# Transformer trunk: gated linear attention, pooling, spatial gating, convolutional feed-forward

A Trainium2 kernel in Tile, and a series of changes to it. Each change is traced through the code, then its result is given.

The kernel runs a trunk over 18 tiles of 128 tokens. In a first stage, `post1` forms decayed queries and keys, chunk states and local attention outputs and stores the queries, states and outputs in DRAM tiles such as `d_q`, `d_e` and `d_o`. A second stage reloads them per group in `SUPERS`: `gate2` and `sgu2` write the high and low parts `mh` and `ml`, and `out2` projects them, adds the residual and stores `d_x`, with `stat2` giving the norm factors `r2`. The feed-forward stage prepares `BLOCKS` through `hprep` or `bmake`, forms gated products in `ffn1` and projects them in `ffn2`, using high and low operand splits in the matmuls. `Pipe` objects emit generator steps on ticks between matmuls, the tensor engine is scheduled manually, and Tile derives the semaphores and slot waits from the tile accesses.

## The inputs

The reference program's inputs, by name, type and shape:

~~~text
x_prompt: float32 [1, 256, 1024]
x_sample: float32 [1, 2048, 1024]
norm1_g: float32 [1, 1024]
w_in: float32 [1, 1024, 2336]
gla_gate_w2: float32 [1, 2, 16, 256]
gla_gate_b: float32 [1, 2, 256]
gla_norm_g: float32 [1, 512]
sgu_ln_g: float32 [1, 256]
sgu_ln_b: float32 [1, 256]
sgu_w: float32 [1, 4, 128, 128]
sgu_b: float32 [1, 4, 128]
pool_w: float32 [1, 4, 64, 64]
pool_scale: float32 [1, 256]
w_o: float32 [1, 1024, 1024]
norm2_g: float32 [1, 1024]
w_ffn_in: float32 [1, 1024, 5632]
conv_w: float32 [1, 3, 2816]
conv_b: float32 [1, 2816]
w_ffn_out: float32 [1, 2816, 1024]
norm_f: float32 [1024]
~~~

## The kernel

This version passes the check below. Parts that the changes do not touch are left out, as marked.

~~~python
import heapq
from contextlib import ExitStack
import numpy as np
import concourse.bass as bass
import concourse.tile as tile
from concourse import mybir
from concourse._compat import with_exitstack
F32 = mybir.dt.float32
F32R = mybir.dt.float32r
U8 = mybir.dt.uint8
AF = mybir.ActivationFunctionType
ALU = mybir.AluOpType
PSUM = bass.MemoryType.PSUM
DRAM = bass.MemoryType.DRAM
P = 128
D = 1024
KD = D // P
S_SAMPLE = 2048
S_PROMPT = 256
T = S_SAMPLE + S_PROMPT
NT = T // P
DFF = 2816
NJ = DFF // P
EPS = 1e-6
W1C = 1312
W2C = 1024
NRAW = 4
NAO = 4
NR = 8
ND = 6
NT1 = 6
NRG = 2
NX = 4
AB = dict(acc=2, sq=1, hh=2, rb=1)
HG = 6
PG = 1
HW1 = 656
NVX = 2
TX = (4, 0, 3, 1)
PA = 8
S2 = (8, 2, 1)
FG = (6, 3, 4, 8, 2, 1)
FF = (4, 2, 4, 3, 2, 0)
# ... lines 44 to 47 left out
HP = (5, 3, 3, 3)
XG = 30
BORDER = ((0, 2, 13), (1, 2, 16), (2, 2, 19), (3, 2, 22), (0, 0, 42), (0, 1, 45), (1, 0, 48), (1, 1, 52),
          (2, 0, 56), (2, 1, 60), (3, 0, 64), (3, 1, 68), (0, 3, 78), (1, 3, 82), (2, 3, 86), (3, 3, 90))
BM = (12, 9, 1, 6, 3)
MAN = ("DVE", "Activation", "Pool", "SP")
G1 = (0, 512, 896, 1312)
PARTS = (3, 3, 3, 3, 3, 3, 4)
NU = max(PARTS)
NUT = 8
CW = 388
C_ID = 0
C_TF = 128
C_TB = 256
C_MF = 384
C_MB = 512
C_IW = 640
C_EL = 642
C_ER = 658
C_N = 674
V_G1 = 0
V_SO = 8
V_G2 = 16
V_NF = 24
V_SB = 32
V_CW = 36
V_CB = V_CW + 3 * NJ
V_N = V_CB + NJ
CH = 384
BLOCKS = [
# ... lines 78 to 81 left out
SUPERS = (((13, 3),), ((9, 4),), ((6, 3),), ((2, 4),), ((0, 2), (16, 2)))
EARLY = 2
NAMES = ("A11", "S1", "S2", "S3", "S4", "A12", "A22")
class Pipe:
    def __init__(self):
        self.pos, self.n, self.heap = 0, 0, []
    def add(self, gen, delay=0):
        self.n += 1
        heapq.heappush(self.heap, (self.pos + delay, self.n, gen))
    def step(self):
# ... lines 92 to 96 left out
        heapq.heappush(self.heap, (max(at, self.pos) + d, n, gen))
    def tick(self):
        self.pos += 1
        while self.heap and self.heap[0][0] <= self.pos:
            self.step()
    def flush(self):
        while self.heap:
            self.step()
@with_exitstack
def trunk(ctx: ExitStack, tc: tile.TileContext, xT, wa, wb, gw2, gb, rows, wsT, plw, wo, w1, w2, vec, cst, yT):
    nc = tc.nc
    V, SC, GP, TE, SY = nc.vector, nc.scalar, nc.gpsimd, nc.tensor, nc.sync
    const = ctx.enter_context(tc.tile_pool(name="const", bufs=1))
    psp = ctx.enter_context(tc.tile_pool(name="psp", bufs=1, space=PSUM))
    dr = ctx.enter_context(tc.tile_pool(name="dr", bufs=1, space=DRAM))
    ctx.enter_context(tc.manual_schedule(engines={mybir.EngineType.PE}))
    def ps(name):
        return psp.tile([P, 512], F32, tag="ps", name=name, bufs=5)
    def pmt(name):
        return psp.tile([P, 512], F32, tag="pm", name=name, bufs=3)
    def rawt(name):
        return rawp.tile([P, 1024], F32, tag="raw", name=name)
    d_q = [dr.tile([P, 512], F32, name=f"dq{i}") for i in range(NT)]
    d_o = [dr.tile([P, 512], F32, name=f"do{i}") for i in range(NT)]
    d_e = [dr.tile([P, 512], F32, name=f"de{i}") for i in range(NT)]
    d_c = [dr.tile([P, 2, 2, P], F32, name=f"dc{i}") for i in range(NT)]
    d_w = [dr.tile([P, KD, P], F32, name=f"dw{c}") for c in range(KD)]
    tiles_of = [[i for s, n in runs for i in range(s, s + n)] for runs in SUPERS]
    d_x = [dr.tile([P, KD, len(ts) * P], F32, name=f"dx{u}") for u, ts in enumerate(tiles_of)]
    d_h = [dr.tile([P, KD, len(ts) * P], F32, name=f"dh{u}") for u, ts in enumerate(tiles_of[:EARLY])]
    d_b = {(b, kk): dr.tile([P, 7, CW], F32, name=f"db{b}_{kk}") for b in range(1, len(BLOCKS)) for kk in range(4)}
    vc = const.tile([P, V_N], F32, name="vc")
    ident = const.tile([P, P], F32, name="ident")
    ones = const.tile([P, P], F32, name="ones")
    V.memset(ones, 1.0)
    mhalf = const.tile([P, 8], F32, name="mhalf")
    V.memset(mhalf, -0.5)
    rr = const.tile([P, NT], F32, name="rr")
    rh = const.tile([P, NT], F32, name="rh")
    cc = const.tile([P, NT, 4], F32, name="cc")
    r2 = const.tile([P, NT], F32, name="r2")
    def split(hi, lo, src, scale=None, eng=None):
        if scale is None:
            SC.activation(hi, src, AF.Copy)
            (eng or V).tensor_tensor(out=lo, in0=src, in1=hi.bitcast(F32), op=ALU.subtract)
        else:
            SC.activation(hi, src, AF.Copy, scale=scale)
            V.scalar_tensor_tensor(out=lo, in0=src, scalar=scale, in1=hi.bitcast(F32),
                                   op0=ALU.mult, op1=ALU.subtract)
    def mm3(out, lh, ll, rhs_h, rhs_l, first, last):
        TE.matmul(out, lh, rhs_h, start=first, stop=False)
        TE.matmul(out, lh, rhs_l, start=False, stop=False)
        TE.matmul(out, ll, rhs_h, start=False, stop=last)
# ... lines 150 to 154 left out
    def pool(name, bufs, side=None):
        return tc.alloc_tile_pool(name=name, bufs=bufs, side=side, reuse_waits="tile")
    rawp = pool("rawp", NRAW)
    swp = pool("swp", 1)
    cs = swp.tile([P, C_N], F32, name="cs")
    tri = swp.tile([P, 2, P], F32R, name="tri")
    msk = swp.tile([P, 2, P], U8, name="msk")
    xpool = pool("xpool", 2)
    vx = pool("vx", 1)
    vk = [vx.tile([P, 2, W2C], F32R, name=f"vk{k}") for k in range(NVX)]
# ... lines 165 to 175 left out
    if True:
# ... lines 177 to 180 left out
        wh = [wp.tile([P, 2, W1C], F32R, name=f"wk{k}") for k in range(KD)]
        XW = 16 + P
        PAD = 8
        xs, post = {}, {}
        def load1(i):
            xt = xpool.tile([P, KD, P], F32, tag="xt", name="xt")
            SY.dma_start(out=xt, in_=xT[i])
            xs[i] = [xt]
        def prep1(i):
            xt = xs[i][0]
            xh = xpool.tile([P, KD, P], F32R, tag="xh", name="xh")
            xl = xpool.tile([P, KD, P], F32R, tag="xl", name="xl")
# ... lines 193 to 199 left out
            sq = sp.tile([P, KD, P], F32, tag="sq", name="sq", bufs=1)
# ... lines 201 to 205 left out
        xt = xpool.tile([P, KD, P], F32, tag="xt", name="xt")
# ... lines 207 to 232 left out
        zw = sp.tile([98, 512], F32R, name="zw", bufs=1)
        SC.activation(zw, zr[:, 0:512], AF.Copy)
        V.tensor_tensor(out=zw[32:64], in0=zr[32:64, 0:512], in1=zw[32:64].bitcast(F32), op=ALU.subtract)
        zl = sp.tile([98, 512], F32R, tag="qd", name="zl", bufs=1)
        V.tensor_tensor(out=zl[96:98], in0=zr[96:98, 0:512], in1=zw[96:98].bitcast(F32), op=ALU.subtract)
        SY.dma_start(out=zw[97:98].bitcast(F32), in_=zl[97:98].bitcast(F32))
        pw = sp.tile([P, 2, P], F32, name="pw", bufs=1)
        SY.dma_start(out=pw, in_=plw)
        NZ = 1
        af = [sp.tile([P, 512], F32, name=f"af{i}", bufs=1) for i in range(NZ)]
        ab = [sp.tile([P, 512], F32, name=f"ab{i}", bufs=1) for i in range(NZ)]
        for t_ in af + ab:
            GP.memset(t_, 0.0)
        lrs = [sp.tile([98, P], F32R, name=f"lrs{i}", bufs=1) for i in range(NZ)]
        for t_ in lrs:
            GP.memset(t_[96:98].bitcast(F32), 1.0)
        def stat1(i):
            pss = ps("pss")
            TE.matmul(pss[:, 0:1], xs[i][2][:, 0], ones[:, 0:1], start=True, stop=True)
            ms = sp.tile([P, 1], F32, tag="ms", name="ms")
# ... lines 253 to 258 left out
        def main1(tiles):
            p1 = {i: sp.tile([P, W1C], F32, tag="p1", name="p1", bufs=3) for i in tiles}
# ... lines 261 to 292 left out
        def post1(i, p1):
            first_of = i in (0, 16)
            last_of = i in (15, 17)
            qv = p1[:, 0:256].rearrange("p (h e d) -> p h e d", h=4, e=1)
            kv = p1[:, 256:512].rearrange("p (h e d) -> p h e d", h=4, e=1)
            vv = p1[:, 512:1024].rearrange("p (h d) -> p h d", h=4)
            lr3 = sp.tile([P, 3, 32], F32, tag="lr3", name="lr3", bufs=1)
# ... lines 300 to 304 left out
            ls = lrs[i % NZ]
            SC.activation(ls[0:96], pt[0:96, 0:P], AF.Copy)
            V.tensor_tensor(out=ls[64:96], in0=pt[64:96, 0:P], in1=ls[64:96].bitcast(F32), op=ALU.subtract)
            xp = sp.tile([P, 2, 2 * PAD + P], F32, tag="xp", name="xp", bufs=3)
            SC.activation(xp[:, :, PAD:PAD + P], pt[:, P:3 * P].rearrange("p (b t) -> p b t", b=2), AF.Copy)
            if last_of:
                pipe.add(pools(i, xp), PA)
            yield 4
            pz = ps("pz")
            TE.matmul(pz, ls, zw, start=True, stop=True)
            e1 = sp.tile([P, 512], F32, tag="e1", name="e1", bufs=1)
            SC.activation(e1, pz, AF.Abs)
            SC.activation(e1, e1, AF.Exp, scale=-1.0)
            SC.activation(e1, e1, AF.Ln, bias=1.0)
            la = sp.tile([P, 512], F32, tag="la", name="la", bufs=1)
            V.scalar_tensor_tensor(out=la, in0=pz, scalar=0.0, in1=e1, op0=ALU.min, op1=ALU.subtract)
            lah = sp.tile([P, 512], F32R, tag="lah", name="lah", bufs=1)
            lal = sp.tile([P, 512], F32R, tag="lal", name="lal", bufs=1)
            split(lah, lal, la)
            yield 9
            pg = ps("pg")
            pgv = v4(pg)
            for e in range(2):
                for n, lx in enumerate((lah, lal)):
                    TE.matmul(pgv[:, :, e], tri[:, e], v4(lx)[:, :, e], start=(n == 0), stop=(n == 1),
                              skip_group_check=True)
            pd = ps("pd")
            for h in range(4):
                TE.transpose(pd[:, h * P:(h + 1) * P], la[:, h * P:(h + 1) * P], ident)
            qd = sp.tile([P, 512], F32, tag="qd", name="qd", bufs=1)
            kd = sp.tile([P, 512], F32, tag="kd", name="kd", bufs=1)
            SC.activation(qd, pg, AF.Exp)
            SC.activation(kd, pg, AF.Exp, scale=-1.0)
            ee = sp.tile([P, 4, 2], F32, tag="ee", name="ee")
            V.tensor_reduce(out=ee.rearrange("p h c -> p (h c)"), in_=pd.rearrange("p (a t) -> p a t", t=64),
                            axis=mybir.AxisListType.X, op=ALU.add)
            SC.activation(ee, ee, AF.Exp, scale=1.0 / 16.0)
            for e in range(2):
                V.scalar_tensor_tensor(out=v4(qd)[:, :, e], in0=qv[:, :, 0], scalar=0.125, in1=v4(qd)[:, :, e],
                                       op0=ALU.mult, op1=ALU.mult)
            V.tensor_tensor(out=v4(kd), in0=kv.to_broadcast([P, 4, 2, 64]), in1=v4(kd), op=ALU.mult)
            if not first_of:
                V.tensor_tensor(out=cc[:, i - 1], in0=state["ee"][:, :, 1], in1=ee[:, :, 0], op=ALU.mult)
            state["ee"] = ee
            yield 6
            ptq, ptk = ps("ptq"), ps("ptk")
            for h in range(4):
                TE.transpose(ptq[:, h * P:(h + 1) * P], qd[:, h * P:(h + 1) * P], ident)
            for h in range(4):
                TE.transpose(ptk[:, h * P:(h + 1) * P], kd[:, h * P:(h + 1) * P], ident)
            qT = sp.tile([P, 512], F32, tag="qT", name="qT")
            kT = sp.tile([P, 512], F32, tag="kT", name="kT", bufs=1)
            SC.activation(qT, ptq, AF.Copy)
            V.tensor_copy(kT, ptk)
            GP.dma_start(out=d_q[i], in_=qT)
            pu = ps("pu")
            for h in range(4):
                TE.matmul(pu[:, h * P:(h + 1) * P], kd[:, h * P:(h + 1) * P], vv[:, h], start=True, stop=True)
            nx = None
            if not last_of:
                nx = sp.tile([P, 512], F32, tag="sx", name="sx")
            if first_of:
                SC.activation(nx[0:64], pu[0:64], AF.Copy)
            else:
                sx = state["sx"]
                SC.activation(sx[64:128], pu[64:128], AF.Copy)
                V.tensor_tensor(out=h4(sx), in0=h4(sx), in1=cc[:, i - 1].rearrange("p (h e) -> p h e", e=1).to_broadcast([P, 4, P]),
                                op=ALU.mult)
                GP.dma_start(out=d_e[i - 1], in_=sx)
                if nx is not None:
                    V.tensor_tensor(out=nx[0:64], in0=pu[0:64], in1=sx[0:64], op=ALU.add)
            state["sx"] = nx
            yield 4
            a0, a1 = af[i % NZ], ab[i % NZ]
            pa = [ps(f"pa{e}") for e in range(2)]
            for h in range(4):
                for e in range(2):
                    TE.matmul(pa[e][:, h * P:(h + 1) * P], kT[64 * e:64 * e + 64, h * P:(h + 1) * P],
                              qT[64 * e:64 * e + 64, h * P:(h + 1) * P], start=True, stop=True)
            for e, at in ((0, a0), (1, a1)):
                V.copy_predicated(h4(at), msk[:, e:e + 1].to_broadcast([P, 4, P]), h4(pa[e]))
            at = sp.tile([P, 512], F32, tag="at", name="at", bufs=1)
            V.tensor_tensor(out=at, in0=a0, in1=a1, op=ALU.add)
            yield 6
            po = ps("po")
            for h in range(4):
                TE.matmul(po[:, h * P:(h + 1) * P], at[:, h * P:(h + 1) * P], vv[:, h], start=True, stop=True)
            os_ = sp.tile([P, 512], F32, tag="os", name="os", bufs=1)
            SC.activation(os_, po, AF.Copy)
            GP.dma_start(out=d_o[i], in_=os_)
            if not last_of:
                yield from pools(i, xp)
        def pools(i, xp):
            if i in (0, 16):
                GP.memset(xp[:, :, 0:PAD], 0.0)
            else:
                pv_ = state["xp"]
                GP.tensor_copy(xp[:, :, 0:PAD], pv_[:, :, P:P + PAD])
                GP.tensor_copy(pv_[:, :, PAD + P:2 * PAD + P], xp[:, :, PAD:2 * PAD])
                yield from pool_tile(i - 1, pv_, i - 1 in (0, 16), False)
            state["xp"] = xp
            if i in (15, 17):
                GP.memset(xp[:, :, PAD + P:2 * PAD + P], 0.0)
                yield from pool_tile(i, xp, False, True)
        def pool_tile(i, xp, first, last):
            W = 2 * PAD + P
            s2 = sp.tile([P, 2, W], F32, tag="s2", name="s2", bufs=1)
            s4 = sp.tile([P, 2, W], F32, tag="s4", name="s4", bufs=1)
            s8 = sp.tile([P, W], F32, tag="s8", name="s8", bufs=1)
            s16 = sp.tile([P, W], F32, tag="s16", name="s16", bufs=1)
# ... lines 415 to 419 left out
            dd = sp.tile([P, 2, P], F32, tag="dd", name="dd", bufs=1)
# ... lines 421 to 432 left out
            co = sp.tile([P, 2, 2, P], F32R, tag="co", name="co", bufs=1)
# ... lines 434 to 464 left out
    if True:
# ... lines 466 to 469 left out
        vk += [wp.tile([P, 2, W2C], F32R, name=f"vk{k}") for k in range(NVX, KD)]
        wh = vk
        ws = wp.tile([P, 4, P], F32, name="ws")
        rw = wp.tile([P, 512], F32, name="rw")
        xs, ld = {}, {}
        ready = pipe.pos + 34
        def hold(d):
            return max(d, ready - pipe.pos)
        def load2(i):
            xt = xpool.tile([P, KD, P], F32, tag="xt", name="xt2")
            SY.dma_start(out=xt, in_=xT[i])
            first_of, last_of = i in (0, 16), i in (15, 17)
            sl = sp2.tile([P, 512], F32, tag="sl", name="sl", bufs=3)
            if last_of:
                GP.memset(sl[64:128], 0.0)
            else:
                SY.dma_start(out=sl[64:128], in_=d_e[i][64:128])
            if first_of:
                GP.memset(sl[0:64], 0.0)
            else:
                SY.dma_start(out=sl[0:64], in_=d_e[i - 1][0:64])
            qT = sp2.tile([P, 512], F32, tag="qT", name="qT2")
            SY.dma_start(out=qT, in_=d_q[i])
            oi = sp2.tile([P, 512], F32, tag="oi", name="oi")
            SY.dma_start(out=oi, in_=d_o[i])
            xh = xpool.tile([P, KD, P], F32R, tag="xh", name="xh2")
            xl = xpool.tile([P, KD, P], F32R, tag="xl", name="xl2")
            xs[i] = (xh, xl)
            ld[i] = (sl, qT, oi)
            yield S2[0]
            SC.activation(xh, xt, AF.Copy)
            yield S2[1]
            V.tensor_tensor(out=xl, in0=xt, in1=xh.bitcast(F32), op=ALU.subtract)
            yield S2[2]
            if not last_of:
                pv_ = ld[i + 1][0]
                for h in range(4):
                    V.scalar_tensor_tensor(out=sl[64:128, h * P:(h + 1) * P], in0=pv_[64:128, h * P:(h + 1) * P],
                                           scalar=cc[64:128, i, h:h + 1], in1=sl[64:128, h * P:(h + 1) * P],
                                           op0=ALU.mult, op1=ALU.add)
        def gla2(i, box):
# ... lines 511 to 517 left out
            sq = sp2.tile([P, 512], F32, tag="sq", name="sq2", bufs=1)
            SC.activation(sq, oi, AF.Square)
            yield 1
            so = sp2.tile([P, 4], F32, tag="so", name="so")
            V.tensor_reduce(out=so, in_=h4(sq), axis=mybir.AxisListType.X, op=ALU.add)
            V.tensor_scalar(out=so, in0=so, scalar1=1.0 / P, scalar2=EPS, op0=ALU.mult, op1=ALU.add)
            yield 1
            GP.tensor_tensor(out=so, in0=so, in1=mhalf[:, 0:4], op=ALU.pow)
            yield 2
            V.tensor_scalar(out=so, in0=so, scalar1=rh[:, i:i + 1], scalar2=None, op0=ALU.mult)
            box["so"] = so
        group = []
        def sgu2(i, pm, get, t0, more):
            uv = sp2.tile([P, 512], F32, tag="uv", name="uv")
            SC.activation(uv, pm, AF.Gelu_apprx_tanh, scale=rr[:, i:i + 1])
            yield 1
            bs = sp2.tile([P, 8], F32, tag="bs", name="bs")
            V.bn_stats(out=bs[:, 0:6], in_=uv[:, 256:512])
            mv = sp2.tile([P, 2], F32, tag="mv", name="mv")
            V.bn_aggr(out=mv, in_=bs[:, 0:6])
            V.tensor_scalar(out=mv[:, 1:2], in0=mv[:, 1:2], scalar1=EPS, scalar2=None, op0=ALU.add)
            yield 1
            GP.tensor_tensor(out=mv[:, 1:2], in0=mv[:, 1:2], in1=mhalf[:, 0:1], op=ALU.pow)
            yield 2
            vn = group[0][2] if group else sp2.tile([P, 2, 256], F32, tag="vn", name="vn", bufs=1)
            v1 = vn[:, len(group)]
            group.append((uv, t0, vn))
            V.tensor_scalar(out=v1, in0=uv[:, 256:512], scalar1=mv[:, 0:1], scalar2=mv[:, 1:2],
                            op0=ALU.subtract, op1=ALU.mult)
            V.tensor_tensor(out=v1, in0=v1, in1=rw[:, 0:256], op=ALU.mult)
            V.tensor_tensor(out=v1, in0=v1, in1=rw[:, 256:512], op=ALU.add)
            if more:
                return
            yield 4
            ready = list(group)
            group.clear()
            m = len(ready)
            pb = ps("pb")
            for h in range(4):
                TE.matmul(pb[:, h * P:h * P + 64 * m], ws[:, h], vn[:, 0:m, h * 64:(h + 1) * 64], start=True, stop=True)
            yield 1
            for n, (uv, _, _) in enumerate(ready):
                for h in range(4):
                    V.scalar_tensor_tensor(out=uv[:, h * 64:(h + 1) * 64], in0=pb[:, h * P + n * 64:h * P + n * 64 + 64],
                                           scalar=vc[:, V_SB + h:V_SB + h + 1], in1=uv[:, h * 64:(h + 1) * 64],
                                           op0=ALU.add, op1=ALU.mult)
            yield hold(3)
            mh, ml = get()
            pt = ps("ptu")
            for n, (uv, _, _) in enumerate(ready):
                for b in range(2):
                    o = (2 * n + b) * P
                    TE.transpose(pt[:, o:o + P], uv[:, b * P:(b + 1) * P], ident)
            yield 1
            for n, (_, t0, _) in enumerate(ready):
                hi, src = mh[:, 4:6, t0:t0 + P], pt[:, 256 * n:256 * n + 256].rearrange("p (b t) -> p b t", t=P)
                SC.activation(hi, src, AF.Copy)
            yield 1
            for n, (_, t0, _) in enumerate(ready):
                hi, src = mh[:, 4:6, t0:t0 + P], pt[:, 256 * n:256 * n + 256].rearrange("p (b t) -> p b t", t=P)
                V.tensor_tensor(out=ml[:, 4:6, t0:t0 + P], in0=src, in1=hi.bitcast(F32), op=ALU.subtract)
        def gate2(i, pm, box, get, t0):
            oi = ld[i][2]
            th = sp2.tile([P, 512], F32, tag="th", name="th")
            SC.activation(th, pm, AF.Tanh, scale=rh[:, i:i + 1])
            yield 1
            V.scalar_tensor_tensor(out=th, in0=th, scalar=1.0, in1=pm, op0=ALU.add, op1=ALU.mult)
            yield 1
            so = box["so"]
            for h in range(4):
                V.scalar_tensor_tensor(out=th[:, h * P:(h + 1) * P], in0=oi[:, h * P:(h + 1) * P],
                                       scalar=so[:, h:h + 1], in1=th[:, h * P:(h + 1) * P], op0=ALU.mult, op1=ALU.mult)
            yield hold(4)
            mh, ml = get()
            pt = ps("ptg")
            for b in range(4):
                TE.transpose(pt[:, b * P:(b + 1) * P], th[:, b * P:(b + 1) * P], ident)
            yield 1
            hi, src = mh[:, 0:4, t0:t0 + P], pt.rearrange("p (b t) -> p b t", t=P)
            SC.activation(hi, src, AF.Copy)
            yield 1
# ... lines 599 to 631 left out
        def wo_load(u, c, a):
            if u == len(SUPERS) - 1:
                rv = box2["acc"].tile([P, 4, P], F32, tag="wr", name="wr", bufs=4)
# ... lines 635 to 640 left out
        def wo_split(c, a):
            if a == 0:
                wx["h"] = box2["o"].tile([P, KD, P], F32R, tag="oh", name="oh")
                wx["l"] = box2["o"].tile([P, KD, P], F32R, tag="ol", name="ol")
            split(wx["h"][:, 4 * a:4 * a + 4], wx["l"][:, 4 * a:4 * a + 4], wx.pop(("raw", c, a)))
        def xr_load(u, c):
            xr = box2["o"].tile([P, 4, P], F32, tag="xr", name="xr")
# ... lines 648 to 651 left out
            return xr
        def stat2(u, acc, alloc):
            pn = ps("pn2")
            for q in range(len(tiles_of[u])):
                o = q % 2 * P
                TE.matmul(pn[:, q:q + 1], acc[q // 2][:, o:o + P], ones[:, 0:1], start=True, stop=True)
            yield 1
            o = 0
            for s, m in SUPERS[u]:
                V.tensor_scalar(out=r2[:, s:s + m], in0=pn[:, o:o + m], scalar1=1.0 / D, scalar2=EPS, op0=ALU.mult, op1=ALU.add)
                o += m
            yield 1
            for s, m in SUPERS[u]:
                GP.tensor_tensor(out=r2[:, s:s + m], in0=r2[:, s:s + m], in1=mhalf[:, 0:m], op=ALU.pow)
            yield 3
            if u < EARLY:
                hjobs.append(u)
                if len(hjobs) == 1:
                    hpipe.add(hmake(alloc))
        def hmake(alloc):
            while hjobs:
                u = hjobs[0]
# ... lines 674 to 697 left out
        def store(dst, src):
            SY.dma_start(out=dst, in_=src)
            return
            yield
        wx = {}
        def look(u):
            return 2 if u == len(SUPERS) - 1 else 3
# ... lines 705 to 714 left out
        def out2(u, get, between=None, begun=None):
            mh, ml = get()
            n = len(tiles_of[u]) * P
            width = 256
            alloc = atmp if between else lambda name: box2["acc"].tile([P, 256], F32, tag=name, name=name, bufs=AB[name])
            acc = [alloc("acc") for _ in range(0, n, width)]
            def sums(c, xf):
                for a, o in zip(acc, range(0, n, width)):
                    w = min(width, n - o)
                    sq = alloc("sq") if c else a
                    SC.activation(sq[:, 0:w], xf[:, o:o + w], AF.Square)
                    yield 1
                    if c:
                        V.tensor_tensor(out=a[:, 0:w], in0=a[:, 0:w], in1=sq[:, 0:w], op=ALU.add)
            for c in range(KD):
                oh, ol, xr = wx.pop("h"), wx.pop("l"), wx.pop(c)
                pw_ = pmt("pw") if c or not begun else begun
                for k in range(KD):
                    if c or not begun or k < 4:
                        mm3(pw_[:, 0:n], oh[:, k], ol[:, k], mh[:, k, 0:n], ml[:, k, 0:n], k == 0 and (c > 0 or not begun),
                            k == (3 if begun and not c else KD - 1))
                    if c + 1 < KD and k in (0, 1):
                        wo_split(c + 1, k)
                    if c + 1 + look(u) < KD and k in (3, 5):
                        wo_load(u, c + 1 + look(u), k // 2 - 1)
                    if c + 1 < KD and k == 6:
                        wx[c + 1] = xr_load(u, c + 1)
                    opipe.tick()
                    (pipe if between else hpipe).tick()
                xf = xr.rearrange("p a t -> p (a t)")[:, 0:n]
                V.tensor_tensor(out=xf, in0=pw_[:, 0:n], in1=xf, op=ALU.add)
                if c + 1 < KD:
                    opipe.add(store(d_x[u][:, c], xf), 1)
                    opipe.add(sums(c, xf), 2)
                else:
                    SY.dma_start(out=d_x[u][:, c], in_=xf)
                    for _ in sums(c, xf):
                        pass
            pipe.add(stat2(u, acc, alloc), 16 if between else 8)
        box2 = {}
        def order_of(runs):
            return [t for s, m in runs for t in reversed(range(s, s + m))]
        def getter(s):
            def get():
                if "o" not in box2:
                    s1p.release()
                    box2["acc"] = pool("accp", 2, "right")
                    box2["o"] = pool("s2o", 2, "right")
                if s not in box2:
                    box2[s] = tuple(box2["o"].tile([P, KD, 512], F32R, tag=f"m{a}", name=f"m{a}", bufs=1) for a in "hl")
                return box2[s]
            return get
# ... lines 767 to 809 left out
    if True:
# ... lines 811 to 814 left out
        def tmp(name):
            return fu.tile([P, CW], F32, tag="t", name=name, bufs=NT1)
        def xtmp(name):
            return ft.tile([P, 2, CW], F32, tag="x", name=name, bufs=NX)
        def atmp(name):
            if name in ("acc", "rb"):
                return ft.tile([P, CW], F32, tag="ac", name=name, bufs=2)
            return ft.tile([P, CW], F32, tag="sq", name=name, bufs=2)
        def begin(gen):
            pipe.add(gen, next(gen))
        def cols_of(segs):
# ... lines 826 to 829 left out
            return col, out
        def load_cols(dst, segs, ks, src):
            for (col, base, S, lo, hi) in cols_of(segs)[1]:
                if lo < 0:
# ... lines 834 to 846 left out
        def width_of(blk):
            return max(cols_of(segs)[0] for segs in blk)
# ... lines 849 to 856 left out
        BP = dict(B11=(0, 0), B21=(0, 1), T3=(1, 0), B22=(1, 1), T1=(2, 0), T2=(2, 1), T4=(3, 0))
        def btiles():
            return [fb.tile([P, 2, 2 if p < 3 else 1, 4, CW], F32R, tag=f"B{p}", name=f"B{p}") for p in range(4)]
        def hprep(blk, box):
            w = box["w"] = width_of(blk)
            B = box["B"] = btiles()
            xs = {0: [load_pair(blk, q, 0, d_h) for q in range(2)]}
            yield 4
            xs[1] = [load_pair(blk, q, 1, d_h) for q in range(2)]
            yield box["wait"]
            def put(n, kk, src, eng=None):
                p, e = BP[n]
                split(B[p][:, 0, e, kk, 0:w], B[p][:, 1, e, kk, 0:w], src, eng=eng)
# ... lines 870 to 885 left out
                yield HP[2]
                put("T4", kk, h[1, 0], GP)
                yield HP[3]
        def bmake(bi):
            blk = BLOCKS[bi]
            w = width_of(blk)
            rb = []
            for segs in blk:
                dg = atmp("rb")
                n, cols = cols_of(segs)
                if n < w:
                    zero(dg[:, n:w])
                for (col, base, S, lo, hi) in cols:
                    if lo < 0:
                        zero(dg[:, col:col + 1])
                    if hi > S:
                        zero(dg[:, col + hi - 1 - lo:col + hi - lo])
                    t = max(lo, 0)
                    while t < min(hi, S):
                        i, r = divmod(base + t, P)
                        e = min(t + P - r, hi, S)
                        SC.activation(dg[:, col + t - lo:col + e - lo], ident[:, r:r + e - t], AF.Copy, scale=r2[:, i:i + 1])
                        t = e
                rb.append(dg[:, 0:w])
            yield BM[0]
            pr = [ps("pr3") for _ in range(2)]
            for q in range(2):
                TE.matmul(pr[q][:, 0:w], ones, rb[q], start=True, stop=True)
            for q in range(2):
                SC.activation(rb[q], pr[q][:, 0:w], AF.Copy)
            for kk in range(4):
                x = [load_pair(blk, q, kk, d_x) for q in range(2)]
                yield BM[1]
                for q in range(2):
                    for a in range(2):
                        k = kk + 4 * a
                        V.scalar_tensor_tensor(out=x[q][:, a], in0=x[q][:, a], scalar=vc[:, V_G2 + k:V_G2 + k + 1],
                                               in1=rb[q], op0=ALU.mult, op1=ALU.mult)
                        yield 2
                yield BM[2]
                y, z = xtmp("y")[:, :, 0:w], xtmp("z")[:, :, 0:w]
                V.tensor_tensor(out=y[:, 0], in0=x[1][:, 0], in1=x[0][:, 0], op=ALU.subtract)
                GP.tensor_tensor(out=x[1][:, 0], in0=x[1][:, 1], in1=x[1][:, 0], op=ALU.subtract)
                GP.tensor_tensor(out=y[:, 1], in0=x[1][:, 1], in1=y[:, 0], op=ALU.subtract)
                GP.tensor_tensor(out=z[:, 0], in0=x[0][:, 1], in1=y[:, 1], op=ALU.subtract)
                yield BM[3]
                for p, t in enumerate((x[0], x[1], y, z)):
                    m = 2 if p < 3 else 1
                    SY.dma_start(out=d_b[bi, kk][:, 2 * p:2 * p + m, 0:w], in_=t[:, 0:m])
                    yield BM[4]
        def bload(bi, box):
            w = box["w"] = width_of(BLOCKS[bi])
            B = box["B"] = btiles()
            got = {}
            def load(kk, p):
                m = 2 if p < 3 else 1
                got[kk, p] = xtmp("b")[:, 0:m, 0:w]
                SY.dma_start(out=got[kk, p], in_=d_b[bi, kk][:, 2 * p:2 * p + m, 0:w])
            todo = [(kk, p) for kk, p, _ in BORDER]
            for kk, p in todo[:NX - 1]:
                load(kk, p)
            at = 0
            for n, (kk, p, tick) in enumerate(BORDER):
                if tick > at:
                    yield tick - at
                    at = tick
                m = 2 if p < 3 else 1
                hi, src = B[p][:, 0, 0:m, kk, 0:w], got.pop((kk, p))
                SC.activation(hi, src, AF.Copy)
                yield 1
                (GP if p % 2 else V).tensor_tensor(out=B[p][:, 1, 0:m, kk, 0:w], in0=src, in1=hi.bitcast(F32), op=ALU.subtract)
                yield 1
                at += 2
                if n + NX - 1 < len(todo):
                    load(*todo[n + NX - 1])
        fw = {i: {} for i in range(len(BLOCKS) * NJ)}
        SUMS = ("S1", "S2", "S3", "S4")
        d_s = [[dr.tile([P, 4, P], F32, name=f"ds{j}_{n}") for n in SUMS] for j in range(NJ)]
        def rawt4(name):
            return fr.tile([P, 4, P], F32, tag="r", name=name, bufs=NR)
# ... lines 966 to 975 left out
        def operand(i, n, src):
            t = fa.tile([P, 2, 4, P], F32R, tag="ao", name=n, bufs=NAO)
# ... lines 978 to 1032 left out
        def astep(n=1):
            for _ in range(n):
                next(ops, None)
# ... lines 1036 to 1039 left out
        def ffn1(i, j, box, us):
            A, B, w = fw[i], box["B"], box["w"]
            no = w - 2
            fast = j == NJ - 1
            def prod(bank, a, b, start):
                for kk in range(4):
                    st = start and kk == 0
                    o, ah, al, bh, bl = bank[:, 0:w], A[a][:, 0, kk], A[a][:, 1, kk], B[BP[b][0]][:, 0, BP[b][1], kk, 0:w], B[BP[b][0]][:, 1, BP[b][1], kk, 0:w]
                    TE.matmul(o, ah, bh, start=st, stop=False, skip_group_check=True)
                    TE.matmul(o, ah, bl, start=False, stop=False, skip_group_check=True)
                    TE.matmul(o, al, bh, start=False, stop=kk == 3, skip_group_check=True)
                    if kk == 0:
                        astep()
                    pipe.tick()
                    hpipe.tick()
            def add(out, a, b):
                V.tensor_tensor(out=out, in0=a, in1=b, op=ALU.add)
            cw = lambda e: vc[:, V_CW + e * NJ + j:V_CW + e * NJ + j + 1]
            out = us[j] = {}
            def gate(q, a, up, d):
                yield d[0]
                t0 = tmp("t0")[:, 0:no]
                SC.activation(t0, a[:, 1:1 + no], AF.Identity, scale=cw(1), bias=vc[:, V_CB + j:V_CB + j + 1])
                yield d[1]
                V.scalar_tensor_tensor(out=t0, in0=a[:, 0:no], scalar=cw(0), in1=t0, op0=ALU.mult, op1=ALU.add)
                V.scalar_tensor_tensor(out=t0, in0=a[:, 2:2 + no], scalar=cw(2), in1=t0, op0=ALU.mult, op1=ALU.add)
                yield d[2]
                SC.activation(t0, t0, AF.Silu)
                yield d[3]
                V.tensor_tensor(out=t0, in0=t0, in1=up[:, 1:1 + no], op=ALU.mult)
                yield d[4]
                uh = fu.tile([P, CW - 2], F32R, tag="uh", name="uh", bufs=NUT)
                ul = fu.tile([P, CW - 2], F32R, tag="ul", name="ul", bufs=NUT)
                SC.activation(uh[:, 0:no], t0, AF.Copy)
                yield d[5]
                V.tensor_tensor(out=ul[:, 0:no], in0=t0, in1=uh[:, 0:no].bitcast(F32), op=ALU.subtract)
                out[q] = uh, ul
            pA, pB, pC, pD, pE = ps("fA")[:, 0:w], ps("fB")[:, 0:w], pmt("fC")[:, 0:w], ps("fD")[:, 0:w], pmt("fE")[:, 0:w]
            prod(pA, "A11", "B11", True)
            e1 = tmp("e1")[:, 0:w]
            SC.activation(e1, pA, AF.Copy)
            prod(pC, "S1", "T1", True)
            prod(pB, "S2", "T2", True)
            e6 = tmp("e6")[:, 0:w]
            add(e6, pB, e1)
            add(e1, pC, e6)
            prod(pD, "S3", "T3", True)
            u3 = tmp("u3")[:, 0:w]
            add(u3, pD, e1)
            prod(pE, "S4", "B22", True)
            add(e1, pE, e1)
            begin(gate(1, e1, u3, GF1 if fast else GD1))
            prod(pA, "A12", "B21", False)
            begin(gate(0, pA, e6, GF0 if fast else GD0))
            prod(pD, "A22", "T4", False)
            add(e6, pD, e6)
        gr, gw = {}, {}
        def loadw2(job):
            j0, n, c, t = job
            gr[job] = fu.tile([P, NU, P], F32, tag="rg", name="rg", bufs=NRG)[:, 0:n]
            SY.dma_start(out=gr[job], in_=w2[c][:, j0:j0 + n])
        def prepw2(job):
            rv, n = gr.pop(job), job[1]
            gh = fu.tile([P, NU, P], F32R, tag="gh", name="gh", bufs=2)
            gl = fu.tile([P, NU, P], F32R, tag="gl", name="gl", bufs=2)
            gw[job] = gh, gl
            SC.activation(gh[:, 0:n], rv, AF.Copy)
            yield 2
            V.tensor_tensor(out=gl[:, 0:n], in0=rv, in1=gh[:, 0:n].bitcast(F32), op=ALU.subtract)
        def before(jobs):
            yield 1
            loadw2(jobs[0])
            loadw2(jobs[1])
            yield 12
            begin(prepw2(jobs[0]))
            yield 5
            begin(prepw2(jobs[1]))
            yield 2
            loadw2(jobs[2])
            loadw2(jobs[3])
        def sqadd(acc, src, no, g=None):
            if acc[1]:
                s = atmp("sq")[:, 0:no]
                SC.activation(s, src, AF.Square)
                yield 2
                (GP if g is None else V).tensor_tensor(out=acc[0], in0=acc[0], in1=s, op=ALU.add)
            else:
                SC.activation(acc[0], src, AF.Square)
                acc[1] = True
            if g is not None:
                SC.activation(src, src, AF.Copy, scale=g)
        def ffn2(jobs, todo, xs, us, no, accs=None, scaled=False, late=False):
            n = jobs[0][1]
            g = {t: gw.pop(jobs[t]) for t, _ in todo}
            py = {(t, q): (ps if q else pmt)("py") for t, sel in todo for q in sel}
            order = [(t, q, k) for t, sel in todo for q in sel for k in range(n)]
            if late:
                a, b = range(n - 1), range(n)
                order = [(t, q, k) for t, q, ks in ((0, 1, a), (0, 0, a), (0, 1, b[-1:]), (1, 1, b), (0, 0, b[-1:]), (1, 0, b))
                         for k in ks]
            for at, (t, q, k) in enumerate(order):
                x2, c, j0 = xs[q], jobs[t][2], jobs[t][0]
                uh, ul = us[j0 + k][q]
                gh, gl = g[t]
                mm3(py[t, q][:, 0:no], gh[:, k], gl[:, k], uh[:, 0:no], ul[:, 0:no], k == 0, k == n - 1)
                if late:
                    if (t, q, k) == (0, 0, n - 1):
                        begin(prepw2(jobs[2]))
                    if at == len(order) - 1:
                        loadw2(jobs[4])
                elif t and at == 0 and t + 1 < len(jobs):
                    begin(prepw2(jobs[t + 1]))
                elif t and at == min(4, len(order) - 1) and t + 3 < len(jobs):
                    loadw2(jobs[t + 3])
                pipe.tick()
                bpipe.tick()
                if k < n - 1:
                    continue
                V.tensor_tensor(out=x2[:, c, 1:1 + no], in0=py[t, q][:, 0:no], in1=x2[:, c, 1:1 + no], op=ALU.add)
                if accs and not (scaled and q == 0 and c == KD - 1):
                    gs = vc[:, V_NF + c:V_NF + c + 1] if scaled and q == 0 else None
                    pipe.add(sqadd(accs[q], x2[:, c, 1:1 + no], no, gs), 3 if len(todo[0][1]) > 1 else 1)
        def load2f(segs, q, w):
            x2 = fu.tile([P, KD, CW], F32, tag=f"x2{q}", name="x2")
# ... lines 1164 to 1168 left out
        def finish(blk, q, xs, no, acc, gaps, nxt=None):
# ... lines 1170 to 1177 left out
            r = ft.tile([P, 4], F32, tag="rt", name="rt", bufs=2)
# ... lines 1179 to 1203 left out
        def last_norm(blk, q, xs, no, acc):
# ... lines 1205 to 1213 left out
            r = ft.tile([P, 4], F32, tag="rt", name="rt", bufs=2)
# ... lines 1215 to 1231 left out
        starts = [sum(PARTS[:q]) for q in range(len(PARTS))]
        box = {"wait": 6}
        pipe.add(hprep(BLOCKS[0], box), 1)
        astep()
# ... lines 1236 to 1248 left out
        for bi, blk in enumerate(BLOCKS):
# ... lines 1250 to 1254 left out
            for q, n in enumerate(PARTS):
# ... lines 1256 to 1260 left out
                jobs = [(j0, n, c, t) for t, (c, _) in enumerate(sels)]
                while todo and todo[0] < min(j0 + n + 1, NJ):
                    j = todo.pop(0)
                    if j == NJ - 1 and not final:
                        pipe.add(bload(bi + 1, nbox))
                    if j == min(j0 + n, NJ - 1):
                        pipe.add(before(jobs))
                    ffn1(bi * NJ + j, j, box, us)
                if q == 1 and not final:
                    bpipe.add(bmake(bi + 1))
                accs = [[atmp("acc")[:, 0:no], False] for _ in range(2)] if lastq else None
                if lastq:
                    bpipe.flush()
                for t, (c, sel) in enumerate(sels):
                    if not lastq or t > 1:
                        ffn2(jobs, [(t, sel)], xs, us, no, accs, final)
                    elif t == 0:
                        ffn2(jobs, [(0, (1, 0)), (1, (1, 0))], xs, us, no, accs, final, True)
                    if lastq and final and c == KD - 1 and sel == (1,):
# ... lines 1280 to 1282 left out
            else:
                nx = {}
                for q in range(2):
                    def nxt(q=q, nx=nx, segs=BLOCKS[bi + 1][q], w=nbox["w"]):
                        nx[q] = load2f(segs, q, w)
                    pipe.add(finish(blk, q, xs, no, accs[q][0], FG, nxt), 14 + 22 * q)
# ... lines 1289 to 1313 left out
def kernel(**inputs):
# ... lines 1315 to 1348 left out
    args = [nc.dram_tensor(f"in_{n}", a.shape, mybir.dt.from_np(a.dtype), kind="ExternalInput").ap() for n, a in arrays.items()]
    y = nc.dram_tensor("out_y", (P, KD, T), F32, kind="ExternalOutput").ap()
# ... lines 1351 to 1358 left out
~~~

## The check

Each version is built for the chip and then run in the instruction-level simulator with its race detector on. The run must end, and the outputs must be finite and agree with the reference within bounds. A version can fail by a data race (a PSUM bank conflict among them), a semaphore race, a deadlock, NaN or inf, wrong values, a read of memory that it has not written, or a refusal by the build. The simulator fills memory that was never written with NaN and refuses most reads of bytes that still belong to an earlier tile. Tile gives a tile its slot at its first write; tiles of one tag take their slots in the order in which the code first writes them, while other ready work may be reordered; a deadlock over slots is found when the kernel is built.

## Change 1, to the kernel above

This one passes the check and is taken as given; a later change starts from it.

~~~diff
--- before.py
+++ after.py
@@ -886,6 +886,27 @@
                 yield HP[2]
                 put("T4", kk, h[1, 0], GP)
                 yield HP[3]
+        def stat3(u):
+            n = len(tiles_of[u]) * P
+            flat = lambda t: t.rearrange("p a t -> p (a t)")[:, 0:n]
+            tiles = []
+            def load(c):
+                tiles.append(flat(xtmp("sx")))
+                SY.dma_start(out=tiles[c], in_=d_x[u][:, c])
+            for c in range(NX - 1):
+                load(c)
+            yield 8
+            for c in range(KD):
+                t = tiles[c]
+                SC.activation(t, t, AF.Square)
+                yield 2
+                if c:
+                    V.tensor_tensor(out=t, in0=tiles[c - 1], in1=t, op=ALU.add)
+                if NX - 1 <= c + 2 < KD:
+                    load(c + 2)
+                yield 2
+            acc = tiles[-1]
+            yield from stat2(u, [acc[:, o:o + 256] for o in range(0, n, 256)], None)
         def bmake(bi):
             blk = BLOCKS[bi]
             w = width_of(blk)
~~~

## Change 2, on top of change 1

This one passes the check and is taken as given; a later change starts from it.

~~~diff
--- before.py
+++ after.py
@@ -745,12 +745,15 @@
                 V.tensor_tensor(out=xf, in0=pw_[:, 0:n], in1=xf, op=ALU.add)
                 if c + 1 < KD:
                     opipe.add(store(d_x[u][:, c], xf), 1)
-                    opipe.add(sums(c, xf), 2)
+                    if not between:
+                        opipe.add(sums(c, xf), 2)
                 else:
                     SY.dma_start(out=d_x[u][:, c], in_=xf)
-                    for _ in sums(c, xf):
-                        pass
-            pipe.add(stat2(u, acc, alloc), 16 if between else 8)
+                    if not between:
+                        for _ in sums(c, xf):
+                            pass
+            if not between:
+                pipe.add(stat2(u, acc, alloc), 8)
         box2 = {}
         def order_of(runs):
             return [t for s, m in runs for t in reversed(range(s, s + m))]
@@ -954,6 +957,10 @@
                     m = 2 if p < 3 else 1
                     SY.dma_start(out=d_b[bi, kk][:, 2 * p:2 * p + m, 0:w], in_=t[:, 0:m])
                     yield BM[4]
+        def bjob(bi):
+            if bi == len(BLOCKS) - 1:
+                yield from stat3(len(SUPERS) - 1)
+            yield from bmake(bi)
         def bload(bi, box):
             w = box["w"] = width_of(BLOCKS[bi])
             B = box["B"] = btiles()
@@ -1287,8 +1294,8 @@
                     if j == min(j0 + n, NJ - 1):
                         pipe.add(before(jobs))
                     ffn1(bi * NJ + j, j, box, us)
-                if q == 1 and not final:
-                    bpipe.add(bmake(bi + 1))
+                if q == (bi == 0) and not final:
+                    bpipe.add(bjob(bi + 1))
                 accs = [[atmp("acc")[:, 0:no], False] for _ in range(2)] if lastq else None
                 if lastq:
                     bpipe.flush()
~~~

## Change 3, to the kernel above

~~~diff
--- before.py
+++ after.py
@@ -583,10 +583,7 @@
             yield 1
             V.scalar_tensor_tensor(out=th, in0=th, scalar=1.0, in1=pm, op0=ALU.add, op1=ALU.mult)
             yield 1
-            so = box["so"]
-            for h in range(4):
-                V.scalar_tensor_tensor(out=th[:, h * P:(h + 1) * P], in0=oi[:, h * P:(h + 1) * P],
-                                       scalar=so[:, h:h + 1], in1=th[:, h * P:(h + 1) * P], op0=ALU.mult, op1=ALU.mult)
+            V.tensor_tensor(out=th, in0=oi, in1=th, op=ALU.mult)
             yield hold(4)
             mh, ml = get()
             pt = ps("ptg")
~~~

In gate2 the change replaces four per-head scalar_tensor_tensor calls, which multiplied oi, a column of so and th, with one tensor_tensor of oi and th. Two things are to be checked: whether th still holds its gated product over all 512 columns in oi's layout, and whether oi carries the per-head factor so when that product reads it.

`th` is a [128, 512] tile. ScalarE writes Tanh of `pm` into it, and the VectorE line with `scalar=1.0, in1=pm` turns it into (th + 1) times pm over all 512 columns. `load2` fills `oi`, also [128, 512], from `d_o[i]`. The removed loop paired columns `h * P:(h + 1) * P` of both tiles, so one elementwise product pairs the same columns. The layout holds.

`gla2` squares `oi` into a separate tile `sq`, reduces it to the [128, 4] tile `so`, applies 1/P, EPS, the power -0.5 and `rh`, and ends with `box["so"] = so`. From the allocation of `so` to that line, nothing writes `oi`. The removed loop was where `scalar=so[:, h:h + 1]` met `oi`, so the product now reads an unscaled `oi`.

`TE.transpose` then sends `th` on to `mh[:, 0:4]`. The missing factor differs per token and head, and `out2` sums these chunks with others and adds `xr`, so it does not cancel. The outputs are finite but wrong.

Verdict: it gives wrong values.

Result: the version gave wrong values.

~~~text
output 0 (1, 256, 1024): relative error 1.220e+00 (under 2e-2 is asked for); farthest at (0, 80, 516): -19.8610782623291 for 26.70331382751465
output 1 (1, 2048, 1024): relative error 1.221e+00 (under 2e-2 is asked for); farthest at (0, 259, 992): -33.243717193603516 for 18.93802261352539
~~~

## Change 4, to the kernel above

~~~diff
--- before.py
+++ after.py
@@ -730,9 +730,13 @@
                 oh, ol, xr = wx.pop("h"), wx.pop("l"), wx.pop(c)
                 pw_ = pmt("pw") if c or not begun else begun
                 for k in range(KD):
-                    if c or not begun or k < 4:
-                        mm3(pw_[:, 0:n], oh[:, k], ol[:, k], mh[:, k, 0:n], ml[:, k, 0:n], k == 0 and (c > 0 or not begun),
-                            k == (3 if begun and not c else KD - 1))
+                    kn = 4 if begun and not c else KD
+                    if k < kn:
+                        for r in (mh, ml):
+                            TE.matmul(pw_[:, 0:n], oh[:, k], r[:, k, 0:n], start=k == 0 and r is mh and kn == KD, stop=False)
+                        for e in (range(k - 2, k - 1) if k < kn - 1 else range(k - 2, k + 1)):
+                            if e >= 0:
+                                TE.matmul(pw_[:, 0:n], ol[:, e], mh[:, e, 0:n], start=False, stop=e == kn - 1)
                     if c + 1 < KD and k in (0, 1):
                         wo_split(c + 1, k)
                     if c + 1 + look(u) < KD and k in (3, 5):
~~~

In out2 the change replaces mm3 with separate matmuls, issuing the ol products two values of k behind the oh products and the remaining ones at the last k. Two things are to be checked: whether every ol[:, e] product enters pw_ exactly once for both values of kn, and whether start and stop fall correctly, including for a bank passed in as begun.

`kn` is 8, or 4 when `begun and not c`. `range(k - 2, k - 1)` names the single value k - 2, and `if e >= 0` drops it at k = 0 and 1. With kn = 8, steps 2 to 6 issue e = 0 to 4 and step 7 issues `range(5, 8)`. With kn = 4, step 2 issues e = 0 and step 3 issues 1, 2, 3. Each `ol` product enters once beside two `oh` products per k: 24 or 12 matmuls, the set `mm3` issued.

The only true `start` is at k = 0 with `r is mh` and kn = 8, the bank's first matmul. The Trainium skill's page on PSUM says this flag clears the written bits of the whole 2 KiB bank; no partial sum stands there yet. For `begun`, start stays false and the products add on. `stop=e == kn - 1` marks the last matmul in both cases.

The delayed reads use e no greater than k, so they need no operand sooner. `oh` and `ol` are locals, and `wo_split(c + 1, k)` fills the other of two `s2o` slots.

Verdict: it passes the check.

Result: the version passed the check.

## Change 5, on top of change 2

~~~diff
--- before.py
+++ after.py
@@ -716,8 +716,8 @@
             mh, ml = get()
             n = len(tiles_of[u]) * P
             width = 256
-            alloc = atmp if between else lambda name: box2["acc"].tile([P, 256], F32, tag=name, name=name, bufs=AB[name])
-            acc = [alloc("acc") for _ in range(0, n, width)]
+            alloc = lambda name: box2["acc"].tile([P, 256], F32, tag=name, name=name, bufs=AB[name])
+            acc = [] if between else [alloc("acc") for _ in range(0, n, width)]
             def sums(c, xf):
                 for a, o in zip(acc, range(0, n, width)):
                     w = min(width, n - o)
@@ -1294,8 +1294,8 @@
                     if j == min(j0 + n, NJ - 1):
                         pipe.add(before(jobs))
                     ffn1(bi * NJ + j, j, box, us)
-                if q == (bi == 0) and not final:
-                    bpipe.add(bjob(bi + 1))
+                if q == 1 and not final:
+                    bpipe.add(bmake(bi + 1))
                 accs = [[atmp("acc")[:, 0:no], False] for _ in range(2)] if lastq else None
                 if lastq:
                     bpipe.flush()
~~~

The change leaves acc empty in out2 when between is set, and queues bmake(bi + 1) at q == 1 for every block that is not final, in place of bjob(bi + 1). Two things are to be checked: whether nothing reached with between set still needs an entry of acc, and whether r2 for the last super's tiles is written before bmake reads it.

`acc` has two users in `out2`: `sums`, through `zip(acc, ...)`, and the argument of `stat2`. In the version it starts from, both calls of `sums` and the `pipe.add(stat2(u, acc, alloc), 8)` stand under `if not between`. With `between` set, the empty list is never indexed and `alloc` is never called, so this place holds.

`stat2` writes `r2[:, s:s + m]` for the runs of its super. `out2` no longer queues it when `between` is set; the substitute was `bjob`, whose `stat3(len(SUPERS) - 1)` ends in `yield from stat2(`. The loop now queues `bmake(bi + 1)` directly and `bjob` has no caller. The last super is `((0, 2), (16, 2))`, so columns 0, 1, 16 and 17 of `r2` stay unwritten.

`d_h` covers `tiles_of[:EARLY]`, tiles 13 to 15 and 9 to 12, so those four tiles enter the feed-forward stage through a `bmake`. Its diagonal step, the `SC.activation` from `ident` into `dg` with `scale=r2[:, i:i + 1]`, precedes its matmuls and reads an `r2` column that nothing has filled.

Verdict: it reads memory that it has not written, or goes out of bounds.

Result: the version read memory that it had not written, or went out of bounds.

~~~text
RuntimeError: Attempt to read data for sbuf tensor r2_169 (id: 13) accessed memory that's uninitialized
~~~
